# A change to a kernel

A Trainium2 kernel in raw Bass. Each change is traced through the code before it is run; then its result is given, and at the end why.

## The inputs

From the reference program:

~~~python
D_MODEL = 1024
BATCH = 1
SEQ = 128
DEPTH = 2
DEC_BATCH = 1
DEC_SEQ = 512
PAST_LEN = 128
GRID_W = 64
HEAD_DIM = 64
N_HEADS = D_MODEL // HEAD_DIM
H_RET = N_HEADS // 2
H_NA = N_HEADS - H_RET
RET_DK = HEAD_DIM
RET_DV = HEAD_DIM
RET_CHUNK = 128
WIN_R = 8
WIN_C = 16
NA_QB = 16
NA_KBW = NA_QB + WIN_C
NA_NCB = GRID_W // NA_QB
MLA_HEADS = N_HEADS
MLA_Q_LORA = 384
MLA_KV_LORA = 256
MLA_NOPE = 64
MLA_ROPE = 32
MLA_V = 64
MLA_SCALE = (MLA_NOPE + MLA_ROPE) ** -0.5
ROPE_BASE = 10000.0
D_FF = 4 * D_MODEL
Q_BLOCK = 128
N_A_LAYERS = (DEPTH + 1) // 2
N_C_LAYERS = DEPTH // 2
EPS = 1e-6
NEG_INF = -1e30
AC_IN = 2 * H_RET * RET_DK + 2 * H_RET * RET_DV + 3 * H_NA * HEAD_DIM
AC_OUT = H_RET * RET_DV + H_NA * HEAD_DIM
C_IN = MLA_Q_LORA + MLA_KV_LORA + MLA_ROPE
kernel_name = 'hybrid_retention_na_mla_flow_step'
~~~

The reference program's inputs, by name, type and shape:

~~~text
x_prompt: float32 [1, 128, 1024]
x_sample: float32 [1, 512, 1024]
state_ret_fwd: float32 [1, 1, 8, 64, 64]
state_ret_bwd: float32 [1, 1, 8, 64, 64]
cache_na_k: float32 [1, 1, 8, 128, 64]
cache_na_v: float32 [1, 1, 8, 128, 64]
cache_mla_ckv: float32 [1, 1, 128, 256]
cache_mla_kpe: float32 [1, 1, 128, 32]
c: float32 [1, 1024]
c_ctx: float32 [1024]
w_ada: float32 [2, 1024, 6144]
b_ada: float32 [2, 6144]
norm_gains: float32 [2, 4, 1024]
w_mlp_in: float32 [2, 1024, 4096]
w_mlp_out: float32 [2, 4096, 1024]
w_in_ac: float32 [1, 1024, 3584]
w_out_ac: float32 [1, 1024, 1024]
ret_decay_fwd: float32 [1, 8]
ret_decay_bwd: float32 [1, 8]
na_rpb: float32 [1, 8, 15, 31]
w_in_c: float32 [1, 1024, 672]
mla_q_norm: float32 [1, 384]
mla_kv_norm: float32 [1, 256]
w_uq: float32 [1, 384, 1536]
w_uk: float32 [1, 256, 1024]
w_uv: float32 [1, 256, 1024]
w_out_c: float32 [1, 1024, 1024]
~~~

## The kernel

This version passes the check below. Parts that the changes do not touch are left out, as marked.

~~~python
from contextlib import ExitStack
import concourse.bass as bass
from concourse import mybir
F32 = mybir.dt.float32
F32R = mybir.dt.float32r
ALU = mybir.AluOpType
ACT = mybir.ActivationFunctionType
AX = mybir.AxisListType
P = 128
D = 1024
KD = D // P
TL, TC = 512, 128
T = TL + TC
NP = 128
HALF = T // 2
ROWS, GRID_W = 8, 64
BLK = P // ROWS
NB = TL // P
# ... lines 19 to 21 left out
KW = 32
NKEY = KW * ROWS
RPB_R, RPB_C = 15, 31
KQ, KKV = 3, 2
ROPE = 32
DFF = 4096
CH = 8
NCH = DFF // (CH * P)
EPS = 1e-6
MLA_SCALE = 96 ** -0.5
# ... lines 32 to 35 left out
SHIFT1, SCALE1, GATE1, SHIFT2, SCALE2, GATE2 = range(6)
A1, G1, A2, G2 = range(4)
ROW_GAIN, ROW_C, ROW_CTX, ROW_QN, ROW_KVN, VROWS = 0, 64, 72, 80, 83, 85
NORMS = (("in0", KD), ("y0a", KD), ("in0m", KD), ("y0m", KD), ("in1", KD), ("cq", KQ), ("ckv", KKV),
         ("y1a", KD), ("in1m", KD), ("y1m", KD))
STAGES = (("ac", 20, "units", "a"), ("rv", 4, "values", ""), ("nv", 4, "values", ""), ("out0", 8, "sweeps", "a"),
          ("up00", 8, "half0", "a"), ("down00", 8, "half0", "d"), ("up00b", 8, "half1", "a"),
          ("down00b", 8, "half1", "d"), ("up01", 8, "units", "a"),
          ("down01", 8, "units", "d"), ("up02", 8, "units", "a"), ("down02", 8, "units", "d"),
          ("up03", 8, "units", "a"), ("down03", 8, "sweeps", "d"),
          ("in_c", 6, "sweeps", "a"), ("uq", 8, "heads", "ad"), ("uk", 2, "keys", "a"), ("uv", 2, "values", ""),
# ... lines 47 to 51 left out
TILES = {name: n for name, n, _, _ in STAGES}
KIND = {name: kind for name, _, kind, _ in STAGES}
PIECES = tuple((name, 2 * n - 2 if kind == "sweeps" else n) for name, n, kind, _ in STAGES)
UNITS = tuple((name, {"units": n, "half0": n, "half1": n, "sweeps": 2 * n, "heads": 2 * n, "keys": 4 * n, "values": 0}[kind], who)
              for name, n, kind, who in STAGES)
def first_of(table):
    out, at = {}, 0
# ... lines 59 to 66 left out
    for _, n, who in UNITS:
# ... lines 68 to 74 left out
    if KIND[name] in ("half0", "half1"):
# ... lines 76 to 81 left out
def unit_piece(name, u):
    n = TILES[name]
    if KIND[name] == "heads":
        return u // 2
    if KIND[name] == "keys":
        return u // 4
    return u if KIND[name] == "units" or u < n else u - 2
# ... lines 89 to 94 left out
NORM_AT = first_of(NORMS)
NORM_NO = {name: n for n, (name, _) in enumerate(NORMS)}
NORM_K = dict(NORMS)
ADD_AT = {name: sum(k - 2 for _, k in NORMS[:n]) for n, (name, _) in enumerate(NORMS)}
PIECE_AT = first_of(PIECES)
UNIT_AT = first_of(UNITS)
EVAC = evacuations()
ADA = {}
MOD_NO = {"in0": 0, "in0m": 1, "in1": 2, "in1m": 3}
# ... lines 104 to 117 left out
OPS = 2 * KD
IN_C = (3, 4, 5, 0, 1, 2)
GROUPS = tuple((0, j) for j in range(4, 12)) + tuple((1, j) for j in range(12))
# ... lines 121 to 126 left out
RES8, MOD8 = {1: (0, 1), 2: (2, 3), 3: (4, 5), 4: (6, 7)}, {6: (0, 1, 2), 7: (3, 4, 5)}
# ... lines 128 to 131 left out
    n, end = OPS * (G_AC if layer == 0 else G_MLP0), OPS * (G_MLP0 if layer == 0 else G_ALL)
# ... lines 133 to 135 left out
    for at, (name, u) in enumerate(units):
# ... lines 137 to 146 left out
def build(nc, i, o):
    top = ExitStack()
    with top:
        def sem(name):
            return top.enter_context(nc.semaphore(name))
# ... lines 152 to 160 left out
        ps = top.enter_context(nc.psum_tensor("ps", [P, 8, 512], F32))
        def first_bank(g):
            if UNIT_AT["uq"] <= g < UNIT_AT["out1"]:
                return 2 * ((g - UNIT_AT["uq"]) % 3)
            return 2 * (g % 2)
        def pair(g, rows=slice(0, P)):
            b = first_bank(g)
            return ps[rows, b:b + 2, 0:HALF]
        def single(g, rows=slice(0, P)):
            return ps[rows, first_bank(g), 0:HALF]
        def half(s):
            return slice(HALF * s, HALF * (s + 1))
        def two(ap):
            return ap.rearrange("p (n c) -> p n c", n=2)
        xT = sb("xT", [P, KD, T])
# ... lines 176 to 179 left out
        vecT = sb("vecT", [P, VROWS])
        badaT = sb("badaT", [P, 2, 48])
        mod = sb("mod", [P, 2, 48, 2])
        coef = sb("coef", [P, 2, 4, KD, 2])
# ... lines 184 to 190 left out
        nt = sb("nt", [P, 2, T])
# ... lines 192 to 222 left out
        hM_hi, hM_lo, r32, s2, h2_hi, h2_lo, yT = lay(
            0, ("hM_hi", [P, KD, T], F32R), ("hM_lo", [P, KD, T], F32R), ("r32", [P, 2, T], F32), ("s2", [P, 2, T], F32),
            ("h2_hi", [P, CH, T], F32R), ("h2_lo", [P, CH, T], F32R), ("yT", [P, KD, T], F32))
        qm, km, vm, ck_hi, ck_lo, rope, kmas, ckn = lay(
            0, ("qm", [P, NH_MLA, T], F32), ("km", [P, NH_MLA, T + NP], F32), ("vm", [P, 6, D], F32),
            ("ck_hi", [P, KKV, T + NP], F32R), ("ck_lo", [P, KKV, T + NP], F32R), ("rope", [P, T], F32),
            ("kmas", [P, T + NP], F32), ("ckn", [P, KKV, T + NP], F32))
        [cT] = lay(40, ("cT", [P, 6, T], F32))
        pastc, tokc, rt = lay(60, ("pastc", [P, 288], F32), ("tokc", [P, 288], F32), ("rt", [P, 2, T], F32))
        cq_hi, cq_lo = lay(88, ("cq_hi", [P, KQ, T], F32R), ("cq_lo", [P, KQ, T], F32R))
# ... lines 233 to 252 left out
        unit_done, act_evac, dve_evac = sem("unit_done"), sem("act_evac"), sem("dve_evac")
# ... lines 254 to 258 left out
        sq_done, added, sums_done, root_done, rs_ready, rstd_done = [
            [sem(f"{n}{s}") for s in range(2)]
            for n in ("sq_done", "added", "sums_done", "root_done", "rs_ready", "rstd_done")]
        x_done, h_full, h_hi_done, h_lo_done = [
            [sem(f"{n}{s}") for s in range(2)] for n in ("x_done", "h_full", "h_hi_done", "h_lo_done")]
# ... lines 264 to 271 left out
        bias_zero, bm_done, past_t, past_out, nk_t, nk_out, nvs_done = [
            sem(n) for n in ("bias_zero", "bm_done", "past_t", "past_out", "nk_t", "nk_out", "nvs_done")]
        na_s, na_max, na_e, na_p, na_t, na_pt, na_pv, na_out = [
            sem(n) for n in ("na_s", "na_max", "na_e", "na_p", "na_t", "na_pt", "na_pv", "na_out")]
        o_hi_done, o_lo_done = sem("o_hi_done"), sem("o_lo_done")
        h2_hi_done, h2_lo_done = sem("h2_hi_done"), sem("h2_lo_done")
        cn_full, cn_hi, cn_lo = sem("cn_full"), sem("cn_hi"), sem("cn_lo")
        pc_t, pc_out, tok_t, tok_out, kmas_done, km_rope, qrope_done, vm_done, vm_out, km_zero = [
            sem(n) for n in ("pc_t", "pc_out", "tok_t", "tok_out", "kmas_done", "km_rope", "qrope_done", "vm_done",
                             "vm_out", "km_zero")]
        c_s, c_max, c_t, c_row = [sem(n) for n in ("c_s", "c_max", "c_t", "c_row")]
        a_s, a_max, r_t, r_copy, pe_rows, hh_done, qb_nope, qb_pe = [
            sem(n) for n in ("a_s", "a_max", "r_t", "r_copy", "pe_rows", "hh_done", "qb_nope", "qb_pe")]
        m_s, m_e, m_pv, m_sum, m_out, sum_a, sum_b = [
            sem(n) for n in ("m_s", "m_e", "m_pv", "m_sum", "m_out", "sum_a", "sum_b")]
        y_t, y_out, y_scaled, y_used, xN_first, xN_done = [
            sem(n) for n in ("y_t", "y_out", "y_scaled", "y_used", "xN_first", "xN_done")]
        class Chain:
            def __init__(self, engine, name):
                self.engine, self.sem, self.n, self.at = engine, sem(name), 0, 0
            def link(self, instruction):
                self.n += 1
                instruction.then_inc(self.sem, 1)
                self.engine.wait_ge(self.sem, self.at + self.n)
# ... lines 296 to 329 left out
            return mats[name][:, :, P * j:P * (j + 1)]
        def sums_at(name, s):
# ... lines 332 to 337 stand in the diff
            for name, k in PIECES:
                if PIECE_AT[name] <= n < PIECE_AT[name] + k:
                    if name == "in_c" and IN_C[piece_tile(name, n - PIECE_AT[name])] == 5:
# ... lines 341 to 343 left out
        def piece_used(n):
            name = [x for x, k in PIECES if PIECE_AT[x] <= n][-1]
            j = n - PIECE_AT[name]
            if name in ("rv", "nv"):
                return v_done, j + 1 + 4 * (name == "nv")
            if name == "uv":
                return vm_done, 6 * (j + 1)
            if name == "uk":
                return unit_done, UNIT_AT["uk"] + 4 * (j + 1)
            if name == "uq":
                return unit_done, UNIT_AT["uq"] + 2 * j + 2
            if KIND[name] == "sweeps" and j >= TILES[name] - 2:
                return unit_done, UNIT_AT[name] + j + 3
            return unit_done, UNIT_AT[name] + j + 1
        def act_split(act, n):
            if n >= PIECE_AT["end"]:
                return
            width = piece_width(n)
            act.wait_ge(w_in[n % STAGE], 16 * (n // STAGE + 1))
            if n >= 2:
                used, count = piece_used(n - 2)
                act.wait_ge(used, count)
            nc.scalar.activation(w_hi[:, n % 2, 0:width], stage[:, n % STAGE, 0:width], ACT.Copy)\
                .then_inc(w_hi_done, 1)
        def dve_split(dve, n):
            if n >= PIECE_AT["end"]:
                return
            width = piece_width(n)
# ... lines 372 to 384 stand in the diff
                .then_inc(ada_in[n % ADA_RING], 16)
# ... lines 386 to 401 left out
        def _(sp):
# ... lines 403 to 528 left out
        def _(pe):
# ... lines 530 to 559 left out
            def sum_squares(name, s):
                at, n, out = NORM_AT[name], NORM_K[name], sums_at(name, s)
                pe.wait_ge(sq_done[s], at + 1)
                if n > 2:
                    pe.wait_ge(added[s], ADD_AT[name] + n - 2)
                for b, tokens in enumerate(blocks(s)):
                    mm(out[:, b:b + 1], rstd[:, tokens], ones[:, 0:1], start=b == 0, stop=False)
                pe.wait_ge(sq_done[s], at + n)
                for b, tokens in enumerate(blocks(s)):
                    last = mm(out[:, b:b + 1], sq[:, (n - 1) % 2, tokens], ones[:, 0:1], start=False, stop=b == 2)
                last.then_inc(sums_done[s], 1)
            def spread_root(name, s):
                no, out = NORM_NO[name], spread(name, s)
                pe.wait_ge(rs_ready[s], no + 1)
                for b, (a, c) in enumerate(((0, 0), (P, 0), (2 * P, HALF - 2 * P))):
                    w = min(P, HALF - a)
                    last = mm(out[:, a:a + w], rs[:, no % 2, 3 * s + b:3 * s + b + 1].to_broadcast([P, P]),
                              ident[:, P - w:P], start=True, stop=True)
                last.then_inc(rstd_done[s], 1)
# ... lines 579 to 833 left out
            def mlp(layer):
                y_name, x_name = f"y{layer}a", f"in{layer}m"
                base = 40 * layer
                for name, c in mlp_stages(layer):
                    s = unit_tile(name, 0)[1] if c == 0 else None
                    for u in range(16 if c == NCH - 1 and name[0] == "d" else 8):
                        at = u + 8 * (name[0] == "d")
                        if name[0] == "u":
                            unit(name, u, KD, P, hM_hi, hM_lo, ready=h_ready(x_name, s) if c == 0 and u == 0 else None,
                                 beside=sums_beside(y_name, x_name, 1, 9, at) if s == 0 else None)
                        else:
                            def ready(k, j):
# ... lines 846 to 857 left out
            def ada_beside(layer, name, u):
                _, steps = ADA[layer]
# ... lines 860 to 866 left out
            def past_keys():
                pe.wait_ge(mla_in, 16 * 3)
                for k in range(KKV):
                    nc.tensor.transpose(ps[:, 6, P * k:P * (k + 1)], pastc[:, P * k:P * (k + 1)], ident[:])
                nc.tensor.transpose(ps[0:ROPE, 7, 0:P], pastc[:, 256:288], ident[:]).then_inc(pc_t, 1)
# ... lines 872 to 882 stand in the diff
                     ready=h_ready("in1", s) if u in (0, 6) else None,
                     beside=beside[u] if u in beside else sums_beside("y0m", "in1", 1, 4, u))
            def latent_sums():
# ... lines 886 to 899 stand in the diff
                        .then_inc(tok_t, 1)
            g0, n0 = UNIT_AT["uk"], PIECE_AT["uk"]
# ... lines 902 to 1078 left out
        def _(act):
# ... lines 1080 to 1089 left out
            def square_root(name, s, features):
                no = NORM_NO[name]
                act.wait_ge(sums_done[s], no + 1)
                if no >= 2:
                    act.wait_ge(rstd_done[s], no - 1)
                f(rs[:, no % 2, 3 * s:3 * s + 3], sums_at(name, s), ACT.Sqrt, scale=1.0 / features, bias=eps[:])\
# ... lines 1096 to 1102 stand in the diff
                square(name, s, u % 8, yT[:, j, half(s)])
            def x_square(name, s, r, k):
                act.wait_ge(x_done[s], KD * r + k + 1)
                square(name, s, k, xT[:, k, half(s)])
            def norm_beside(y_name, x_name, s, r, at, residuals, last, operands):
                if at == 0:
                    square_root(y_name, s, D)
                for k in residuals.get(at, ()):
                    x_square(x_name, s, r, k)
                if at == last:
# ... lines 1113 to 1121 stand in the diff
                if n >= 2:
                    act.wait_ge(mod_t, n - 1)
                f(modrow_a[:, n % 2, :], ps[0:2, n % 2, 0:ADA_W], ACT.Copy).then_inc(modrow_done, 1)
            act.wait_ge(rows_out, 1)
            f(cexp[:], vecT[:, ROW_C:ROW_C + 16], ACT.Exp, scale=-1.0).then_inc(c_exp, 1)
# ... lines 1127 to 1132 left out
            for k in range(KD):
                square("in0", 1, k, xT[:, k, half(1)])
            mod_rows(6)
            square_root("in0", 0, D)
# ... lines 1137 to 1142 stand in the diff
            def row_copy(p, bank):
# ... lines 1144 to 1150 stand in the diff
                last.then_inc(act_evac, 1)
                if j in GATE_AT:
                    m = GATE_AT.index(j)
                    act.wait_ge(act_evac, EVAC[8 + m][0])
# ... lines 1155 to 1159 left out
                if j == 5:
                    act.wait_ge(decay_in, 16 * 3)
                    f(lg[:, 0, :], dec[:], ACT.Exp, scale=LN2).then_inc(decay_exp, 1)
                if j == 8:
                    act.wait_ge(decay_arg, 1)
                    f(lg[:, 2, :], lg[:, 1, :], ACT.Ln).then_inc(decay_exp, 1)
# ... lines 1166 to 1175 stand in the diff
                if h:
                    act.wait_ge(d_used, h)
                f(dmat[:, h % 4, :], dist[:], ACT.Exp, scale=out_lg[:, h:h + 1])
                f(dback[:], dist[:], ACT.Exp, scale=back_lg[:, h:h + 1]).then_inc(d_exp, 1)
# ... lines 1180 to 1248 left out
            def up(name, u, v):
                g, (j, s) = UNIT_AT[name] + u, unit_tile(name, u)
                cols = slice(0, T) if s is None else half(s)
                act.wait_ge(unit_done, g + 1)
                if v >= 2:
                    act.wait_ge(h2_lo_done, v - 1)
                if s is None:
                    f(two(r32[:, v % 2, :]), pair(g), ACT.Relu).then_inc(act_evac, 1)
                else:
                    f(r32[:, v % 2, cols], single(g), ACT.Relu).then_inc(act_evac, 1)
                act.wait_ge(act_evac, EVAC[g][0])
                f(h2_hi[:, j, cols], r32[:, v % 2, cols], ACT.Square).then_inc(h2_hi_done, 1)
# ... lines 1261 to 1268 stand in the diff
                    f(yT[:, j, half(s)], single(g), ACT.Copy).then_inc(act_evac, 1)
            def ada_beside(layer, name, u):
                _, steps = ADA[layer]
                if ("copy", name, u) in steps:
                    row_copy(steps["copy", name, u], 6)
            def mlp(layer):
                y_name, x_name, v = f"y{layer}a", f"in{layer}m", 40 * layer
                for name, c in mlp_stages(layer):
                    early = c == 0 and unit_tile(name, 0)[1] == 0
                    for u in range(16 if c == NCH - 1 and name[0] == "d" else 8):
# ... lines 1279 to 1298 stand in the diff
            def past_copies():
                act.wait_ge(pc_t, 1)
                for k in range(KKV):
                    f(ckn[:, k, TL:TL + NP], ps[:, 6, P * k:P * (k + 1)], ACT.Copy)
                act.wait_ge(km_zero, 3)
                f(kmas[64:96, TL:TL + NP], ps[0:ROPE, 7, 0:P], ACT.Copy).then_inc(pc_out, 1)
            for u in range(12):
                g, (j, s) = UNIT_AT["in_c"] + u, unit_tile("in_c", u)
                j = IN_C[j]
                if u == 0:
                    y_square("y0m", "down03", 15)
                    for k in (6, 7):
                        operand("in1", 0, k, hM_hi)
# ... lines 1312 to 1330 stand in the diff
                if j < KQ:
                    act.wait_ge(act_evac, EVAC[g][0])
                    square("cq", s, (u - 3) % 3, cT[:, j, half(s)])
                elif u >= 10:
                    act.wait_ge(act_evac, EVAC[g][0])
# ... lines 1336 to 1340 left out
            square_root("ckv", 1, KKV * P)
            act.wait_ge(act_evac, EVAC[UNIT_AT["in_c"] + 11][0])
# ... lines 1343 to 1379 stand in the diff
                f(k_hi[e][64:96, 0:TL], turned, ACT.Copy)
                f(k_hi[e][64:96, TL:T], plain, ACT.Copy, scale=0.0)
# ... lines 1382 to 1440 left out
            for p in range(MLA_PAIRS):
                for i in range(10):
# ... lines 1443 to 1449 left out
                    if p and i == 8:
# ... lines 1451 to 1457 stand in the diff
            y_square("y1m", "down13", 15)
            square_root("y1m", 1, D)
            for k in range(KD):
                act.wait_ge(y_t, k + 1)
                src = ps[:, 2 * (k % 2):2 * (k % 2) + 2, :].rearrange("p n c -> p (n c)")[:, 0:T]
                f(ytok[:, :, P * k:P * (k + 1)], src.rearrange("p (b f) -> p b f", b=5), ACT.Copy).then_inc(y_out, 1)
        @block.vector
        def _(dve):
            chain = Chain(dve, "dve_chain")
            link = chain.link
            tt, ts, stt = nc.vector.tensor_tensor, nc.vector.tensor_scalar, nc.vector.scalar_tensor_tensor
            def root(name, s):
                no = NORM_NO[name]
                dve.wait_ge(root_done[s], no + 1)
                nc.vector.reciprocal(rs[:, no % 2, 3 * s:3 * s + 3], rs[:, no % 2, 3 * s:3 * s + 3])\
                    .then_inc(rs_ready[s], 1)
# ... lines 1474 to 1494 stand in the diff
                dve.wait_ge(rstd_done[s], NORM_NO["y1m"] + 1)
# ... lines 1496 to 1499 left out
            def last_tile(k, s, done):
                link(scaled(k, s))
                for out, y, x in result_parts(k, s):
                    last = tt(out, y, x, ALU.add)
                last.then_inc(done, 1)
            def coefficients(layer, part):
                which = {SCALE1: A1, GATE1: G1, SCALE2: A2, GATE2: G2}.get(part)
# ... lines 1507 to 1513 left out
            def mod_columns(c):
                dve.wait_ge(mod_t, c + 1)
                cols = ps[:, 2 + c % 2, 0:4].rearrange("p (j g) -> p j g", g=2)
# ... lines 1517 to 1522 left out
            def mod_pair(p, bank):
                layer, first = GROUPS[2 * p]
                dve.wait_ge(row_t, p + 1)
                cols = ps[:, bank, :].rearrange("p (j c) -> p j c", j=4)
                for h in range(2):
                    at = slice(4 * (first + h), 4 * (first + h) + 4)
# ... lines 1529 to 1576 left out
            root("in0", 0)
            root("in0", 1)
# ... lines 1579 to 1584 stand in the diff
            y, w, ln, z, z2, s, big, out = [lg[:, n, :] for n in range(8)]
            back = lg[:, 0, 0:8]
            def decay_start():
                dve.wait_ge(decay_exp, 1)
                link(ts(w, y, -1.0, 1.0, ALU.mult, ALU.add))
                ts(w, w, 1e-30, None, ALU.max).then_inc(decay_arg, 1)
# ... lines 1591 to 1617 left out
            pair_at = {11: 0, 17: 1}
# ... lines 1619 to 1625 stand in the diff
                    mod_pair(pair_at[n], 6)
# ... lines 1627 to 1634 left out
                if n - 2 in GATE_AT:
                    m = GATE_AT.index(n - 2)
                    dve.wait_ge(g_exp, m + 1)
                    link(ts(nt[:, m % 2, :], nt[:, m % 2, :], 1.0, None, ALU.add))
# ... lines 1639 to 1645 stand in the diff
                link(nc.vector.tensor_reduce(mean, src, AX.X, ALU.add))
                link(ts(mean, mean, -1.0 / HD, None, ALU.mult))
                return tt(dst, src, mean[:, :, None].to_broadcast([P, mean.shape[1], HD]), ALU.add)
            for b in range(5):
                src = ps[:, V_BANKS[b], :]
# ... lines 1651 to 1657 stand in the diff
                link(tt(dmat[:, h % 4, :], dmat[:, h % 4, :], dback[:], ALU.min))
                diagonal = two(dmat[:, h % 4, :])[:, :, 384:512]
                tt(diagonal, diagonal, ident[:, None, :].to_broadcast([P, 2, P]), ALU.add).then_inc(d_used, 1)
# ... lines 1661 to 1717 left out
            def na_rowmin(t, e):
# ... lines 1719 to 1723 left out
                add = bm[:, n % 2, e, :] if b < NB else bm[:, 0, 0, NKEY:NKEY + NP]
# ... lines 1725 to 1744 left out
            for t in range(1, N_NA + 4):
# ... lines 1746 to 1748 left out
                for e in range(2):
                    if t <= N_NA:
# ... lines 1751 to 1763 stand in the diff
                    root(x[0], s)
                for k in tiles.get(at, ()):
                    modulate(*x, s, k)
            def project_out(layer):
# ... lines 1768 to 1777 stand in the diff
                ops, steps = ADA[layer]
                for name, c in mlp_stages(layer):
                    early = c == 0 and unit_tile(name, 0)[1] == 0
                    for u in range(16 if c == NCH - 1 and name[0] == "d" else 8):
                        if early and name[0] == "u" and u == 0:
# ... lines 1783 to 1795 stand in the diff
                            dve.wait_ge(act_evac, EVAC[g][0])
                            link(tt(s2[:, v % 2, cols], r32[:, v % 2, cols], r32[:, v % 2, cols], ALU.mult))
                            v += 1
                            dve.wait_ge(h2_hi_done, v)
# ... lines 1800 to 1812 stand in the diff
                        else:
                            y_, p_ = yT[:, j, half(s)], single(g)
                        if c == 0:
                            nc.vector.tensor_copy(y_, p_).then_inc(dve_evac, 1)
                        else:
                            tt(y_, y_, p_, ALU.add).then_inc(dve_evac, 1)
# ... lines 1819 to 1824 stand in the diff
                        modulate("in1", 1, A1, SHIFT1, 0, k)
# ... lines 1826 to 1855 stand in the diff
                        last = tt(nt[:, k, half(s)], cT[:, KQ + k, half(s)], spread("ckv", s), ALU.mult)
                    link(last)
                    gain = vecT[:, ROW_KVN + k:ROW_KVN + k + 1]
                    ts(ckn[:, k, 0:TL], nt[:, k, 0:TL], gain, None, ALU.mult)
                    ts(ckn[:, k, TL + NP:T + NP], nt[:, k, TL:T], gain, None, ALU.mult).then_inc(cn_full, 1)
                dve.wait_ge(act_evac, EVAC[UNIT_AT["in_c"] + 11][0])
                tt(rt[0:ROPE, 0, 0:TL], cT[0:ROPE, 5, 0:TL], rope[0:ROPE, 0:TL], ALU.mult)
                link(tt(rt[0:ROPE, 1, 0:TL], cT[ROPE:64, 5, 0:TL], rope[ROPE:64, 0:TL], ALU.mult))
                tt(kmas[64:96, 0:TL], rt[0:ROPE, 0, 0:TL], rt[0:ROPE, 1, 0:TL], ALU.add).then_inc(km_rope, 1)
            for h in range(NH_MLA):
# ... lines 1866 to 1884 stand in the diff
                dve.wait_ge(c_s, g + 1)
# ... lines 1886 to 1915 left out
            def inverse(bank, c):
                cols = slice(P * c, P * (c + 1))
# ... lines 1918 to 1930 left out
            for p in range(MLA_PAIRS):
                for i in range(8):
# ... lines 1933 to 1946 left out
                    if p and i == 7:
# ... lines 1948 to 1954 stand in the diff
            for c in range(4):
# ... lines 1956 to 1970 left out
        def _(pool):
            sub = nc.gpsimd.tensor_tensor
# ... lines 1973 to 1986 left out
            def add_square(name, s, k):
# ... lines 1988 to 1991 left out
                    pool.wait_ge(added[s], ADD_AT[name] + k - 1)
# ... lines 1993 to 1999 stand in the diff
                    add_square("in0", s, k)
# ... lines 2001 to 2013 left out
            def bias_window(h, u):
                at = bias[:, h, u:u + 1]
# ... lines 2016 to 2028 left out
            def norm_beside(x_name, s, at, residuals, tiles):
                for k in residuals.get(at, ()):
                    add_square(x_name, s, k)
                for k in tiles.get(at, ()):
                    low_part(x_name, s, k, hM_hi, hM_lo)
            def sweeps(y_name, x_name):
# ... lines 2035 to 2045 left out
            sweeps("y0m", "in1")
# ... lines 2047 to 2053 left out
            nc.gpsimd.memset(rope[96:P, TL:T], 0.0).then_inc(km_zero, 1)
            pool.wait_ge(km_zero, 3)
            for u in range(6):
                norm_beside("in1", 1, u, RES6, MOD6)
            for k in range(3, KD):
# ... lines 2059 to 2071 stand in the diff
            pool.wait_ge(stored, 16 * 6)
            pool.wait_ge(qrope_done, NH_MLA)
# ... lines 2074 to 2127 left out
    part = np.arange(P)
# ... lines 2129 to 2140 left out
        first = int(np.clip(b * BLK - 8, 0, GRID_W - KW))
# ... lines 2142 to 2152 left out
    rope = np.concatenate([cos, sin, cos * MLA_SCALE, sin * MLA_SCALE]).astype(np.float32)
# ... lines 2154 to 2176 left out
~~~

## The check

Each version is built for the chip and then run in the instruction-level simulator with its race detector on. The run must end, and the outputs must be finite and agree with the reference within bounds. A version can fail by a data race, a semaphore race, a deadlock, NaN or inf, wrong values, a read of memory that it has not written, or a refusal by the build. The simulator fills memory that was never written with NaN and refuses most reads of bytes that still belong to an earlier tile.

## Change 1, to the kernel above

~~~diff
--- before.py
+++ after.py
@@ -332,6 +332,9 @@
             return ps[:, 7 - s, 480:483]
         def spread(name, s):
             return ps[:, 7 - s if name == "ckv" else 4 + s, 0:HALF]
+        def norm_place(name, s, k):
+            n = 2 * (k % 2) + s if name == "in0" else k % 4
+            return nt[:, n // 2, HALF * (n % 2):HALF * (n % 2 + 1)]
         def blocks(s):
             return [slice(HALF * s + a, HALF * s + a + P) for a in (0, P, HALF - P)]
         def piece_width(n):
@@ -372,13 +375,8 @@
             dve.wait_ge(w_hi_done, n + 1)
             nc.vector.tensor_tensor(w_lo[:, n % 2, 0:width], stage[:, n % STAGE, 0:width],
                                     w_hi[:, n % 2, 0:width].bitcast(F32), ALU.subtract).then_inc(w_lo_done, 1)
-        def next_piece(name, u):
-            following = [x for x, _, _, _ in STAGES][[x for x, _, _, _ in STAGES].index(name) + 1:]
-            if u + 1 < dict((x, n) for x, n, _ in UNITS)[name]:
-                n, m = unit_piece(name, u + 1), unit_piece(name, u)
-                new = n >= TILES[name] or KIND[name] != "sweeps" or u + 1 < TILES[name]
-                return PIECE_AT[name] + n if new and n != m else None
-            return PIECE_AT[following[0]] if following else None
+        def split_after(g):
+            return [n + 2 for n in range(PIECE_AT["end"] - 2) if piece_used(n) == (unit_done, g + 1)]
         def load_ada(queue, n):
             src = i["w_ada"][0].rearrange("(k p) m -> p k m", p=P)
             queue.dma_start(ada_a[:, n % ADA_RING], src[:, :, ADA_W * n:ADA_W * (n + 1)])\
@@ -872,11 +870,8 @@
             def query_sums():
                 pe.wait_ge(pc_out, 1)
                 sum_squares("cq", 0)
-            def query_spread():
-                spread_root("cq", 0)
-                spread_root("cq", 1)
-            beside = {6: {0: past_keys}, 8: {0: query_sums}, 9: {4: lambda: sum_squares("cq", 1)},
-                      10: {4: query_spread}}
+            beside = {6: {0: past_keys}, 7: {0: query_sums}, 8: {0: lambda: spread_root("cq", 0)},
+                      9: {4: lambda: sum_squares("cq", 1)}, 10: {0: lambda: spread_root("cq", 1)}}
             for u in range(12):
                 j, s = unit_tile("in_c", u)
                 unit("in_c", u, KD, 64 if IN_C[j] == 5 else P, hM_hi, hM_lo,
@@ -886,14 +881,14 @@
                 sum_squares("ckv", 0)
                 sum_squares("ckv", 1)
             for h in range(NH_MLA):
-                ready = (lambda k, j: pe.wait_ge(cn_lo, k + 1)) if h == 0 else None
+                ready = (lambda k, j: pe.wait_ge(cn_lo, KQ + k + 1)) if h == 0 else None
                 unit("uq", h, KQ, P, cq_hi, cq_lo, ready=ready, base=P * (h % 2), wide=2 * P,
                      beside={2: latent_sums} if h == 0 else None)
                 if h == 1:
                     spread_root("ckv", 0)
                     spread_root("ckv", 1)
                 if h == 6:
-                    pe.wait_ge(cn_lo, KQ + KKV)
+                    pe.wait_ge(cn_lo, 2 * KQ + KKV)
                     for k in range(KKV):
                         nc.tensor.transpose(ps[:, 6, P * k:P * (k + 1)], ckn[:, k, TL + NP:T + NP], ident[:])
                     nc.tensor.transpose(ps[:, 7, 0:ROPE], cT[0:ROPE, 5, TL:T], ident[0:ROPE, 0:ROPE])\
@@ -1096,7 +1091,7 @@
                     .then_inc(root_done[s], 1)
             def operand(name, s, k, out):
                 act.wait_ge(h_full[s], KD * MOD_NO[name] + k + 1)
-                f(out[:, k, half(s)], nt[:, k % 2, half(s)], ACT.Copy).then_inc(h_hi_done[s], 1)
+                f(out[:, k, half(s)], norm_place(name, s, k), ACT.Copy).then_inc(h_hi_done[s], 1)
             def y_square(name, stage, u):
                 j, s = unit_tile(stage, u)
                 act.wait_ge(dve_evac, EVAC[UNIT_AT[stage] + u][1])
@@ -1113,9 +1108,8 @@
                     square_root(x_name, s, D)
                 for k in operands.get(at, ()):
                     operand(x_name, s, k, hM_hi)
-            def split_next(name, u):
-                n = next_piece(name, u)
-                if n is not None:
+            def split(name, u):
+                for n in split_after(UNIT_AT[name] + u):
                     act_split(act, n)
             def mod_rows(n):
                 act.wait_ge(ada_done, n + 1)
@@ -1137,6 +1131,7 @@
             square_root("in0", 1, D)
             mod_rows(7)
             act_split(act, 0)
+            act_split(act, 1)
             for k in range(KD):
                 for s in range(2):
                     operand("in0", s, k, hA_hi)
@@ -1144,7 +1139,7 @@
                 act.wait_ge(ada_red, p + 1)
                 f(ada_rows[p], ps[:, bank, :], ACT.Copy).then_inc(row_out, 1)
             for j in range(20):
-                act_split(act, j + 1)
+                act_split(act, j + 2)
                 act.wait_ge(unit_done, j + 1)
                 dst, scale = ((oT, 1.0), (kT, HD ** -0.5), (gate, 1.0), (oT[:, 4:KD], HD ** -0.5), (kn, 1.0))[j // 4]
                 last = f(two(dst[:, j % 4, 0:T]), pair(j), ACT.Copy, scale=scale)
@@ -1166,10 +1161,9 @@
                 if j == 11:
                     act.wait_ge(decay_arg, 2)
                     f(kdec[:], kdec[:], ACT.Exp).then_inc(decay_exp, 1)
-            for n in range(21, 29):
+            row_copy(2, 1)
+            for n in range(22, 30):
                 act_split(act, n)
-                if n == 21:
-                    row_copy(2, 1)
             def head_decays(h):
                 if h >= 4:
                     act.wait_ge(qe_done, (h - 4) // 2 + 1)
@@ -1261,8 +1255,8 @@
             def project_out(layer):
                 name, y_name, x_name = f"out{layer}", f"y{layer}a", f"in{layer}m"
                 for u in range(16):
-                    split_next(name, u)
                     norm_beside(y_name, x_name, 0, 2 * layer, u - 8, RES8, 5, MOD8)
+                    split(name, u)
                     g, (j, s) = UNIT_AT[name] + u, unit_tile(name, u)
                     act.wait_ge(unit_done, g + 1)
                     square(y_name, s, u % 8, single(g))
@@ -1279,20 +1273,20 @@
                         if early and name[0] == "u" and u == 0:
                             for k in (6, 7):
                                 operand(x_name, 0, k, hM_hi)
-                        split_next(name, u)
                         if early:
                             norm_beside(y_name, x_name, 1, 2 * layer, u + 8 * (name[0] == "d"), RES16, 9, MOD16)
                         ada_beside(layer, name, u)
-                        if name[0] == "u":
-                            up(name, u, v)
-                            v += 1
-                        elif c == NCH - 1:
+                        if c == NCH - 1 and name[0] == "d":
                             if u:
                                 y_square(f"y{layer}m", name, u - 1)
                             if layer == 0:
                                 norm_beside("y0m", "in1", 0, 1, u - 8, RES8, 5, MOD8)
                             elif u == 8:
                                 square_root("y1m", 0, D)
+                        split(name, u)
+                        if name[0] == "u":
+                            up(name, u, v)
+                            v += 1
             head_pair_high(7)
             project_out(0)
             mlp(0)
@@ -1312,19 +1306,20 @@
                 if u == 6:
                     for k in range(3, KD):
                         operand("in1", 1, k, hM_hi)
-                split_next("in_c", u)
                 if u < 6:
                     norm_beside("y0m", "in1", 1, 1, u, RES6, 4, MOD6)
+                if u == 6:
+                    past_copies()
                 if u == 7:
-                    past_copies()
+                    square_root("cq", 0, KQ * P)
+                if u in (9, 11):
+                    s_ = u // 11
+                    for k in range(KQ):
+                        act.wait_ge(cn_full, KQ * s_ + k + 1)
+                        f(cq_hi[:, k, half(s_)], nt[:, k % 2, half(s_)], ACT.Copy).then_inc(cn_hi, 1)
                 if u == 9:
-                    square_root("cq", 0, KQ * P)
-                if u == 10:
                     square_root("cq", 1, KQ * P)
-                if u == 11:
-                    for k in range(KQ):
-                        act.wait_ge(cn_full, k + 1)
-                        f(cq_hi[:, k, :], nt[:, k % 2, :], ACT.Copy).then_inc(cn_hi, 1)
+                split("in_c", u)
                 act.wait_ge(unit_done, g + 1)
                 m = 64 if j == 5 else P
                 f(cT[0:m, j, half(s)], single(g, slice(0, m)), ACT.Copy).then_inc(act_evac, 1)
@@ -1343,37 +1338,33 @@
             f(kmas[64:96, TL + NP:T + NP], cT[0:ROPE, 5, TL:T], ACT.Copy).then_inc(km_rope, 1)
             for h in range(NH_MLA):
                 g = UNIT_AT["uq"] + h
-                if h % 2 == 0:
-                    act_split(act, PIECE_AT["uq"] + h // 2 + 1)
+                split("uq", h)
                 act.wait_ge(unit_done, g + 1)
                 if h == 0:
-                    act.wait_ge(cn_lo, KQ)
+                    act.wait_ge(cn_lo, 2 * KQ)
                 f(two(qm[0:64, h, :]), pair(g, slice(0, 64)), ACT.Copy, scale=MLA_SCALE)
                 f(two(qm[96:P, h, :]), pair(g, slice(64, 96)), ACT.Copy, scale=MLA_SCALE).then_inc(act_evac, 1)
                 if h == 1:
                     act.wait_ge(pc_out, 1)
                     for k in range(KKV):
-                        act.wait_ge(cn_full, KQ + k + 1)
+                        act.wait_ge(cn_full, 2 * KQ + k + 1)
                         f(ck_hi[:, k, :], ckn[:, k, :], ACT.Copy).then_inc(cn_hi, 1)
                 if h == 7:
                     act.wait_ge(tok_t, 1)
                     f(tokc[:, 0:256], ps[:, 6, 0:256], ACT.Copy)
                     f(tokc[:, 256:288], ps[:, 7, 0:ROPE], ACT.Copy).then_inc(tok_out, 1)
-            act_split(act, PIECE_AT["uk"] + 1)
             act.wait_ge(tok_out, 1)
             act.wait_ge(stored, 16 * 6)
             act.wait_ge(qrope_done, NH_MLA)
             act.wait_ge(km_rope, 2)
             for m in range(8):
                 g = UNIT_AT["uk"] + m
-                if m == 4:
-                    act_split(act, PIECE_AT["uv"])
+                split("uk", m)
                 act.wait_ge(unit_done, g + 1)
                 for s in range(2):
                     src = ps[64 * s:64 * s + 64, first_bank(g):first_bank(g) + 2, 0:384]
                     last = f(km[0:64, 2 * m + s, :].rearrange("p (n c) -> p n c", n=2), src, ACT.Copy)
                 last.then_inc(act_evac, 1)
-            act_split(act, PIECE_AT["uv"] + 1)
             def rounded_sides(e):
                 act.wait_ge(vm_done, 6 * (e + 1))
                 plain, turned = km[64:96, 0, TL:T], km[64:96, 0, 0:TL]
@@ -1451,7 +1442,8 @@
                         pair_high(p - 1)
                     if p == MLA_PAIRS - 1 and i == 3:
                         act.wait_ge(r_t, NH_MLA)
-                        act_split(act, PIECE_AT["out1"])
+                        for n in range(2):
+                            act_split(act, PIECE_AT["out1"] + n)
             pair_high(MLA_PAIRS - 1)
             project_out(1)
             mlp(1)
@@ -1474,21 +1466,25 @@
             def residual(name, layer, which, r, s, k):
                 first, cols = KD * r, half(s)
                 dve.wait_ge(rstd_done[s], NORM_NO[name] + 1)
-                if k >= 2:
-                    dve.wait_ge(x_done[s], first + k - 1)
-                link(tt(nt[:, k % 2, cols], yT[:, k, cols], spread(name, s), ALU.mult))
+                if k >= 4:
+                    dve.wait_ge(x_done[s], first + k - 3)
+                place = norm_place(name, s, k)
+                link(tt(place, yT[:, k, cols], spread(name, s), ALU.mult))
                 for a, b, g in HALVES[s]:
-                    last = stt(xT[:, k, a:b], nt[:, k % 2, a:b], coef[:, layer, which, k, g:g + 1],
+                    last = stt(xT[:, k, a:b], place[:, a - HALF * s:b - HALF * s], coef[:, layer, which, k, g:g + 1],
                                xT[:, k, a:b], ALU.mult, ALU.add)
                 last.then_inc(x_done[s], 1)
             def modulate(name, layer, which, shift, s, k):
                 cols = half(s)
                 dve.wait_ge(rstd_done[s], NORM_NO[name] + 1)
-                if k >= 2:
-                    dve.wait_ge(h_lo_done[s], KD * MOD_NO[name] + k - 1)
-                link(tt(nt[:, k % 2, cols], xT[:, k, cols], spread(name, s), ALU.mult))
+                back = 2 if name == "in0" else 4
+                if k >= back:
+                    dve.wait_ge(h_lo_done[s], KD * MOD_NO[name] + k - back + 1)
+                place = norm_place(name, s, k)
+                link(tt(place, xT[:, k, cols], spread(name, s), ALU.mult))
                 for a, b, g in HALVES[s]:
-                    last = ts(nt[:, k % 2, a:b], nt[:, k % 2, a:b], coef[:, layer, which, k, g:g + 1],
+                    part = place[:, a - HALF * s:b - HALF * s]
+                    last = ts(part, part, coef[:, layer, which, k, g:g + 1],
                               mod[:, layer, 8 * shift + k, g:g + 1], ALU.mult, ALU.add)
                 last.then_inc(h_full[s], 1)
             def scaled(k, s):
@@ -1579,6 +1575,7 @@
             mod_columns(6)
             mod_columns(7)
             dve_split(dve, 0)
+            dve_split(dve, 1)
             for k in range(KD):
                 for s in range(2):
                     modulate("in0", 0, A1, SHIFT1, s, k)
@@ -1619,7 +1616,7 @@
             ops_at = {n: (5 * (n - 1), 5) for n in range(1, 20)}
             ops_at[20] = (95, 1)
             for n in range(1, 24):
-                dve_split(dve, n)
+                dve_split(dve, n + 1)
                 if n in ops_at:
                     ada_ops(*ops_at[n])
                 if n in pair_at:
@@ -1639,7 +1636,7 @@
                     link(nc.vector.reciprocal(nt[:, m % 2, :], nt[:, m % 2, :]))
                     tt(gate[:, m, :], gate[:, m, :], nt[:, m % 2, :], ALU.mult).then_inc(g_done, 1)
             mod_pair(2, 1)
-            dve_split(dve, 24)
+            dve_split(dve, 25)
             dve.wait_ge(v_done, 4)
             def centred(dst, src, mean):
                 src, dst = [x.rearrange("p (h d) -> p h d", d=HD) for x in (src, dst)]
@@ -1651,7 +1648,7 @@
                 if b == NB:
                     nc.vector.tensor_copy(rvc[:], src)
                 centred(rv[:, b, :], src, vmean[:, b, :]).then_inc(v_out, 1)
-            for n in range(25, 29):
+            for n in range(26, 30):
                 dve_split(dve, n)
             def smaller_decay(h):
                 dve.wait_ge(d_exp, h + 1)
@@ -1751,13 +1748,14 @@
                         na_norm(t - 1, e)
                 if t >= 4:
                     na_store(t - 4)
-            def split_next(name, u):
-                n = next_piece(name, u)
-                if n is not None:
+            def split(name, u):
+                for n in split_after(UNIT_AT[name] + u):
                     dve_split(dve, n)
             def norm_beside(y, x, s, at, residuals, last, tiles):
                 if at == 0:
                     root(y[0], s)
+                if at == 1 and s:
+                    dve.wait_ge(h_lo_done[0], KD * (MOD_NO[x[0]] + 1))
                 for k in residuals.get(at, ()):
                     residual(*y, s, k)
                 if at == last:
@@ -1768,10 +1766,10 @@
                 name = f"out{layer}"
                 y, x = (f"y{layer}a", layer, G1, 2 * layer), (f"in{layer}m", layer, A2, SHIFT2)
                 for u in range(16):
-                    split_next(name, u)
                     if u == 8:
                         dve.wait_ge(act_evac, EVAC[UNIT_AT[name] + 7][0])
                     norm_beside(y, x, 0, u - 8, RES8, 5, MOD8)
+                    split(name, u)
             def mlp(layer):
                 y, x = (f"y{layer}a", layer, G1, 2 * layer), (f"in{layer}m", layer, A2, SHIFT2)
                 v = 40 * layer
@@ -1783,13 +1781,20 @@
                             for k in (6, 7):
                                 modulate(*x, 0, k)
                             dve.wait_ge(act_evac, EVAC[UNIT_AT[f"out{layer}"] + 15][0])
-                        split_next(name, u)
                         if early:
                             norm_beside(y, x, 1, u + 8 * (name[0] == "d"), RES16, 9, MOD16)
                         if (name, u) in ops:
                             ada_ops(*ops[name, u])
                         if ("columns", name, u) in steps:
                             mod_pair(steps["columns", name, u], 6)
+                        if c == NCH - 1 and layer == 0 and name[0] == "d":
+                            norm_beside(("y0m", 0, G2, 1), ("in1", 1, A1, SHIFT1), 0, u - 8, RES8, 5, MOD8)
+                        elif c == NCH - 1 and name[0] == "d":
+                            if u == 8:
+                                root("y1m", 0)
+                            for k in RES8.get(u - 8, ()):
+                                last_tile(k, 0, xN_first)
+                        split(name, u)
                         g, (j, s) = UNIT_AT[name] + u, unit_tile(name, u)
                         cols = slice(0, T) if s is None else half(s)
                         if name[0] == "u":
@@ -1800,13 +1805,6 @@
                             tt(h2_lo[:, j, cols], s2[:, (v - 1) % 2, cols], h2_hi[:, j, cols].bitcast(F32), ALU.subtract)\
                                 .then_inc(h2_lo_done, 1)
                             continue
-                        if c == NCH - 1 and layer == 0:
-                            norm_beside(("y0m", 0, G2, 1), ("in1", 1, A1, SHIFT1), 0, u - 8, RES8, 5, MOD8)
-                        elif c == NCH - 1:
-                            if u == 8:
-                                root("y1m", 0)
-                            for k in RES8.get(u - 8, ()):
-                                last_tile(k, 0, xN_first)
                         dve.wait_ge(unit_done, g + 1)
                         if s is None:
                             y_, p_ = two(yT[:, j, :]), pair(g)
@@ -1819,6 +1817,17 @@
             dve.wait_ge(stored, 16 * 4)
             project_out(0)
             mlp(0)
+            def query_full(s, k):
+                dve.wait_ge(rstd_done[s], NORM_NO["cq"] + 1)
+                dve.wait_ge(h_lo_done[1], KD * (MOD_NO["in1"] + 1))
+                link(tt(nt[:, k % 2, half(s)], cT[:, k, half(s)], spread("cq", s), ALU.mult))
+                ts(nt[:, k % 2, half(s)], nt[:, k % 2, half(s)], vecT[:, ROW_QN + k:ROW_QN + k + 1], None, ALU.mult)\
+                    .then_inc(cn_full, 1)
+            def query_low(s, k):
+                dve.wait_ge(cn_hi, KQ * s + k + 1)
+                tt(cq_lo[:, k, half(s)], nt[:, k % 2, half(s)], cq_hi[:, k, half(s)].bitcast(F32), ALU.subtract)\
+                    .then_inc(cn_lo, 1)
+                dve.wait_ge(cn_lo, KQ * s + k + 1)
             for u in range(12):
                 if u == 0:
                     for k in (6, 7):
@@ -1826,30 +1835,31 @@
                 if u == 6:
                     for k in range(3, KD):
                         modulate("in1", 1, A1, SHIFT1, 1, k)
-                split_next("in_c", u)
                 if u < 6:
                     norm_beside(("y0m", 0, G2, 1), ("in1", 1, A1, SHIFT1), 1, u, RES6, 4, MOD6)
+                if u == 7:
+                    root("cq", 0)
                 if u == 9:
-                    root("cq", 0)
-                if u == 10:
+                    query_low(0, 0)
+                    query_full(0, 2)
+                    query_low(0, 1)
+                    query_low(0, 2)
                     root("cq", 1)
-            dve.wait_ge(rstd_done[0], NORM_NO["cq"] + 1)
-            dve.wait_ge(rstd_done[1], NORM_NO["cq"] + 1)
-            for k in range(KQ):
-                if k >= 2:
-                    dve.wait_ge(cn_lo, k - 1)
-                for s in range(2):
-                    last = tt(nt[:, k % 2, half(s)], cT[:, k, half(s)], spread("cq", s), ALU.mult)
-                link(last)
-                ts(nt[:, k % 2, :], nt[:, k % 2, :], vecT[:, ROW_QN + k:ROW_QN + k + 1], None, ALU.mult)\
-                    .then_inc(cn_full, 1)
+                if u in (8, 10):
+                    query_full(u // 10, 0)
+                    query_full(u // 10, 1)
+                if u == 11:
+                    query_low(1, 0)
+                    query_full(1, 2)
+                    query_low(1, 1)
+                    query_low(1, 2)
+                split("in_c", u)
             root("ckv", 0)
             root("ckv", 1)
-            dve_split(dve, PIECE_AT["uq"] + 1)
             def key_latents():
                 for s in range(2):
                     dve.wait_ge(rstd_done[s], NORM_NO["ckv"] + 1)
-                dve.wait_ge(cn_lo, KQ)
+                dve.wait_ge(cn_lo, 2 * KQ)
                 dve.wait_ge(pc_out, 1)
                 for k in range(KKV):
                     for s in range(2):
@@ -1866,19 +1876,13 @@
                 g = UNIT_AT["uq"] + h
                 if h == 2:
                     key_latents()
-                if h and h % 2 == 0:
-                    dve_split(dve, PIECE_AT["uq"] + h // 2 + 1)
-                dve.wait_ge(act_evac, EVAC[g][0])
-                if h:
-                    dve.wait_ge(qrope_done, h)
-                for s_, (a, b) in enumerate(((0, HALF), (HALF, T))):
-                    bank = first_bank(g) + s_
-                    tt(rt[64:96, 0, a:b], ps[64:96, bank, 0:b - a], rope[64:96, a:b], ALU.mult)
-                    last = tt(rt[64:96, 1, a:b], ps[96:P, bank, 0:b - a], rope[96:P, a:b], ALU.mult)
-                last.then_inc(dve_evac, 1)
+                split("uq", h)
+                dve.wait_ge(unit_done, g + 1)
+                if h >= 2:
+                    dve.wait_ge(qrope_done, h - 1)
+                tt(two(rt[64:P, h % 2, :]), pair(g, slice(64, P)), two(rope[64:P, :]), ALU.mult).then_inc(dve_evac, 1)
                 dve.wait_ge(dve_evac, EVAC[g][1])
-                tt(qm[64:96, h, :], rt[64:96, 0, :], rt[64:96, 1, :], ALU.add).then_inc(qrope_done, 1)
-            dve_split(dve, PIECE_AT["uk"] + 1)
+                tt(qm[64:96, h, :], rt[64:96, h % 2, :], rt[96:P, h % 2, :], ALU.add).then_inc(qrope_done, 1)
             dve_split(dve, PIECE_AT["uv"])
             dve_split(dve, PIECE_AT["uv"] + 1)
             def context_peaks(g):
@@ -1948,7 +1952,8 @@
                         dve.wait_ge(m_pv, CTX + NKB * p)
                         pair_scaled(p - 1)
                 if p == MLA_PAIRS - 1:
-                    dve_split(dve, PIECE_AT["out1"])
+                    for n in range(2):
+                        dve_split(dve, PIECE_AT["out1"] + n)
             for e in range(2):
                 late_sums(MLA_PAIRS - 1, e)
             dve.wait_ge(m_sum, MLA_PAIRS)
@@ -1993,7 +1998,7 @@
                 sub(rstd[:, half(s)], rstd[:, half(s)], sq[:, k % 2, half(s)], ALU.add).then_inc(added[s], 1)
             def low_part(name, s, k, hi, lo):
                 pool.wait_ge(h_hi_done[s], KD * MOD_NO[name] + k + 1)
-                sub(lo[:, k, half(s)], nt[:, k % 2, half(s)], hi[:, k, half(s)].bitcast(F32), ALU.subtract)\
+                sub(lo[:, k, half(s)], norm_place(name, s, k), hi[:, k, half(s)].bitcast(F32), ALU.subtract)\
                     .then_inc(h_lo_done[s], 1)
             for s in range(2):
                 for k in range(KD):
@@ -2059,13 +2064,10 @@
                 low_part("in1", 1, k, hM_hi, hM_lo)
             for s in range(2):
                 add_square("cq", s, 1)
-            for k in range(KQ):
-                pool.wait_ge(cn_hi, k + 1)
-                sub(cq_lo[:, k, :], nt[:, k % 2, :], cq_hi[:, k, :].bitcast(F32), ALU.subtract).then_inc(cn_lo, 1)
             for k in range(KKV):
-                pool.wait_ge(cn_hi, KQ + k + 1)
+                pool.wait_ge(cn_hi, 2 * KQ + k + 1)
                 sub(ck_lo[:, k, :], ckn[:, k, :], ck_hi[:, k, :].bitcast(F32), ALU.subtract).then_inc(cn_lo, 1)
-            pool.wait_ge(cn_lo, KQ + KKV)
+            pool.wait_ge(cn_lo, 2 * KQ + KKV)
             pool.wait_ge(km_rope, 2)
             pool.wait_ge(pc_out, 1)
             pool.wait_ge(tok_out, 1)
~~~

### Trace

1. Hunks, in order.
   - `norm_place` is added: four half-width slots in `nt` ([P, 2, 640]), or the old layout for "in0".
   - `next_piece` becomes `split_after(g)`, built from `piece_used`.
   - PE `beside` for "in_c": the "cq" sums of half 0 move to unit 7 and the "cq" spreads to units 8 and 10. `cn_lo` thresholds change to `KQ + k + 1` and `2 * KQ + KKV`.
   - ACT: `operand` reads `norm_place`, `split` replaces `split_next`, a second early split is added, and pieces 22 to 29 replace 21 to 28.
   - ACT "in_c": past copies at 6, cq root at 7, cq_hi halves at 9 and 11. `cn_full` thresholds rise by KQ.
   - ACT "uq" and "uk" use `split`; `out1` gets two splits.
   - DVE: `residual` and `modulate` look back four slots, `query_full` and `query_low` are new, and the query rope is rewritten.
   - Pool: `low_part` reads `norm_place`, the cq low loop is removed, and thresholds rise.

2. Slots of `norm_place`. For a name other than "in0", k=0..3 gives n=0..3, so columns 0:320 and 320:640 of row 0, then of row 1; k=4 returns to slot 0. In `residual`, s=1 with a=320, b=512 becomes 0:192 inside the slot, which fits. Is slot reuse covered? `modulate` at k=4 waits `h_lo_done[s] >= KD*MOD_NO + 1`, which is the low part of k=0. `residual` at k=4 waits `x_done >= first + 1`. The s=0 and s=1 passes now share slots, and `if at == 1 and s: dve.wait_ge(h_lo_done[0], KD * (MOD_NO[x[0]] + 1))` holds s=1 until all eight s=0 low parts have been read. That closes it, provided residuals start at step 1; `RES8` does, while `RES16` and `RES6` are left out.

3. Weight splits. PIECE counts: ac 0..19, rv 20..23, nv 24..27, out0 from 28 with 14 pieces. ACT splits 0 and 1 early, then j+2 = 2..21, then 22..29. DVE splits 0 and 1, then 2..24, then 25, then 26..29. For out0 u=0, `piece_used(28)` is unit 1, so piece 30 follows. For u=5, piece 33 gives 35. For u=6 and 7 nothing matches, because j=6 is used at unit 9. At u=8 piece 36 comes. At u=15, j=13 gives unit 16 and the second piece of the next stage. No piece is missed or doubled.

4. Can the split block? `act_split(n)` waits for `piece_used(n-2)`, here `unit_done >= g+1`, which in the stages that ACT evacuates it waits for anyway before evacuating unit g. Unit g's own pieces were split earlier, so PE can finish it. In "uq", h=1 gives uq piece 2 and h=15 gives uk piece 1. In "uk", m=3 and m=7 give uv 0 and 1. DVE gets uk 0 and 1 from `split("uq", h)` and then uv 0 and 1 explicitly. Pieces out1 0 and 1 are explicit on both engines, since uv's users are on `vm_done`. This closes.

5. Query normalisation. `query_full(0,0)` and `(0,1)` raise `cn_full` to 2. At u=9 ACT waits 1, 2, 3 in turn. DVE runs `query_low(0,0)` after `cn_hi >= 1`, then `query_full(0,2)` into slot 0, so 3 arrives. `query_low` waits `cn_lo` to 1, so the slot has been read. The second half runs the same way with 4..6, and latents take `cn_full` 7 and 8. `cn_lo` is raised by DVE to 6, then by Pool to 8 only after `cn_hi >= 7`. ACT reaches that after waiting `cn_full >= 7`, which DVE issues behind `cn_lo >= 6`. The increments of the two engines are ordered. The thresholds agree.

6. PE for cq: sums(0) at unit 7, root on ACT at u=7, reciprocal on DVE at u=7, spread at unit 8. ACT's `past_copies` at u=6 precedes `pc_out`, which `query_sums` at unit 7 awaits. Transposes are placed at unit 6. No circular wait appears in the printed lines.

7. The query rope, operands first. The old code wrote both products to partitions 64:96 (`rt[64:96, 0, a:b]`, `rt[64:96, 1, a:b]`), so the add had two inputs at start partition 64. The new multiply is `tt(two(rt[64:P, h % 2, :]), pair(g, slice(64, P)), two(rope[64:P, :]), ALU.mult)`: one PSUM input, one SBUF input, both at 64. That is legal in itself. It leaves the second product in partitions 96:128.

8. The add is `tt(qm[64:96, h, :], rt[64:96, h % 2, :], rt[96:P, h % 2, :], ALU.add)`. `tt` is `nc.vector.tensor_tensor`. `rt` comes from `lay`, an SBUF tensor [P, 2, T]. The two SBUF tensor inputs start at partitions 64 and 96, in quadrants 2 and 3. Is that allowed? The Trainium skill's page "VectorE: DVE Perf Modes" states that the compiler back end compares start partitions of the SBUF inputs of `tensor_tensor` and refuses the instruction with NCC_IBIR297 when they differ. Nothing exempts this one: both inputs are SBUF and neither is a pointer scalar. It is emitted for all 16 heads. The other rope add, `kmas[64:96, 0:TL]`, takes both `rt` inputs from 0:ROPE, so it keeps the rule.

9. The same hunk drops `dve.wait_ge(act_evac, EVAC[g][0])` in favour of `unit_done >= g+1`. At h=3, g's banks are `2*(3%3)` = 0 and 1. ACT reads rows 64:96 of both banks after the same `unit_done`, and DVE reads rows 64:128. Nothing orders these two reads. The skill's "PSUM — Partial Sum Buffer" counts read against read by two engines on one bank and quadrant as a collision. That is a second fault, but it needs a run to show.

10. `rt` reuse: head h writes slot h%2 after `qrope_done >= h-1`, when head h-2's add has read it. This closes.

11. Ranking. The mismatched start partitions are static and are met while building, on every schedule. The unordered PSUM reads come later, in the simulator, if the build lets the kernel through. The remaining counts balance. The forecast is a refusal by the build, with a bank conflict as the alternative.

Verdict before the run: the build refuses it (chance of passing: 4 in 100).

### Result

The version failed with a data race.

~~~text
PsumBankConflict: PSUM bank conflict (core 0): Activation READ(ps) and the earlier DVE READ(ps) both use PSUM bank 0, partitions 64-95, and nothing orders them: the earlier instruction is DVE instruction #1206 and engine Activation is only synchronized with DVE instructions through #1202.
Prior Instruction I-17624 : DVE TensorTensor wait:S[unit_done]>=137 out=[dt.float32@rt_set+81920:[[1280, 64], [1, 640]]] in=[dt.float32@ps_set+262144:[[4096, 64], [512, 2], [1, 320]], dt.float32@rope_set+40960:[[640, 64], [1, 640]]] op=AluOpType.mult  update:S[dve_evac]++1
Current Instruction I-13837 : ACT Activation out=[dt.float32@qm_set+983040:[[10240, 32], [1, 640]]] in=[dt.float32@ps_set+262144:[[4096, 32], [512, 2], [1, 320]], 0, 0.10206207261596575, 0] func=ActivationFunctionType.Copy  update:S[act_evac]++1
~~~

## Trying a fix

Step 9 found it. The message shows it already at h=0: `unit_done>=137` is g=136, banks 0 and 1, where ACT's copy into `qm[96:P]` meets DVE's multiply on partitions 64-95. The multiply must again wait for ACT's evacuation. Step 8's predicted refusal did not appear.

~~~diff
--- before.py
+++ after.py
@@ -1878,5 +1878,5 @@
                     key_latents()
                 split("uq", h)
-                dve.wait_ge(unit_done, g + 1)
+                dve.wait_ge(act_evac, EVAC[g][0])
                 if h >= 2:
                     dve.wait_ge(qrope_done, h - 1)
~~~

ACT raises `act_evac` on its last read of the pair, after its own `unit_done` wait, so DVE's read follows both PE and ACT. No cycle appears: at h=0 ACT needs `cn_lo` 6, which DVE raised earlier, and at h=1 it evacuates before waiting for `cn_full`. The count is the old one. The risks are later faults that the run has not reached, including the add's inputs at 64 and 96. Chance of passing: 77 in 100.

The patched version passed the check.

The pass confirms that the restored `act_evac` wait closes the race and that the build takes the adds with inputs at 64 and 96; the version was not run on a chip. It cures the fault and keeps the single multiply and the alternating `rt` slots. It gives up DVE's overlap with ACT's copies, including the 0:64 copy, whose quadrants DVE does not read. The rule itself asks only for some order of the two reads, so "must again wait" above was too strict: DVE's read first and ACT's second would meet it as well.

## Why change 1 failed

The rule comes from the Trainium skill's "PSUM — Partial Sum Buffer": two engines must not use one bank × 32-partition quadrant unordered, even for two reads. Before the change, the wait on ACT's evacuation kept DVE's read behind ACT's.

A chip would be harmed wherever the reads overlap: the page reports `PSUM_COLLISION` and wrong data for ScalarE-read against VectorE-read.

The trace in hindsight. Step 9 found the pair, and step 11 misranked it below step 8's refusal. Step 9 also said that it "needs a run to show", but the printed replacement of the `act_evac` wait by a `unit_done` wait was direct evidence.

Step 8 assumed that this check's build applies the back-end rule. The failing version already went through the build, and the patched version keeps `tt(qm[64:96, h, :], rt[64:96, h % 2, :], rt[96:P, h % 2, :], ALU.add)` and passes. The page's sentence is about the compiler back end, and this check did not apply that refusal.

Step 8 also stopped at the refusal and did not ask whether such adds can hang the engine. Head 4's multiply waits `qrope_done` only to 3, and no split or `key_latents` lies between the adds of heads 3 and 4. By the VectorE page's trn2 model this pair still does not hang: the multiply has only one SBUF input, and head 4's add is itself held, because its input at partition 96 starts in another quadrant than the last SBUF read, at 64.

To carry over. When a wait on another engine's evacuation is relaxed to a wait on the producer, compare both readers' banks and 32-partition quadrants: read against read in one quadrant of one bank still needs an order. A refusal that a page ascribes to the compiler back end holds for builds that apply it, and this pass says nothing of those; unless the check is known to apply it, it should not outrank a conflict that the printed code already shows.
